# A change to a kernel

A Trainium2 kernel in raw Bass for eight cores. Each change is traced through the code before it is run; then its result is given, and at the end why.

## The inputs

From the reference program:

~~~python
D_MODEL = 1024
BATCH = 1
SEQ = 2048
DEPTH = 1
MIX_WIDTH = D_MODEL
HGRN_WIDTH = D_MODEL // 2
HGRN_EXPAND = 128
HGRN_HEADS = HGRN_WIDTH // HGRN_EXPAND
HGRN_DV = HGRN_WIDTH // HGRN_HEADS
HGRN_CHUNK = 64
FOX_WIDTH = MIX_WIDTH - HGRN_WIDTH
FOX_HEAD_DIM = 64
FOX_HEADS = FOX_WIDTH // FOX_HEAD_DIM
Q_BLOCK = 128
D_FF = 4 * D_MODEL
NORM_EPS = 1e-6
SPLIT_SIZES = (HGRN_WIDTH, HGRN_WIDTH, HGRN_WIDTH, HGRN_WIDTH,
               FOX_WIDTH, FOX_WIDTH, FOX_WIDTH, FOX_HEADS)
IN_COLS = sum(SPLIT_SIZES)
SPLIT_POINTS = tuple(int(v) for v in np.cumsum(SPLIT_SIZES)[:-1])
kernel_name = "hymba_hgrn2_fox_hybrid"
_drawn_inputs = setup_inputs
def setup_inputs(seed: int = 0) -> dict:
    key = jax.random.key(seed)
    ks = jax.random.split(key, 12)
    f32 = jnp.float32
    x = jax.random.normal(ks[0], (BATCH, SEQ, D_MODEL), f32)
    lower_bounds = 0.1 * jax.random.normal(ks[1], (DEPTH, HGRN_WIDTH), f32)
    norm1_w = 1.0 + 0.02 * jax.random.normal(ks[2], (DEPTH, D_MODEL), f32)
    w_in = jax.random.normal(ks[3], (DEPTH, D_MODEL, IN_COLS), f32) * D_MODEL ** -0.5
    fox_f_bias = jax.random.uniform(ks[4], (DEPTH, FOX_HEADS), f32, minval=0.0, maxval=3.0)
    q_norm_w = 1.0 + 0.02 * jax.random.normal(ks[5], (DEPTH, FOX_HEAD_DIM), f32)
    k_norm_w = 1.0 + 0.02 * jax.random.normal(ks[6], (DEPTH, FOX_HEAD_DIM), f32)
    hgrn_norm_w = 1.0 + 0.02 * jax.random.normal(ks[7], (DEPTH, HGRN_DV), f32)
    w_out = jax.random.normal(ks[8], (DEPTH, MIX_WIDTH, D_MODEL), f32) * MIX_WIDTH ** -0.5
    norm2_w = 1.0 + 0.02 * jax.random.normal(ks[9], (DEPTH, D_MODEL), f32)
    w_up = jax.random.normal(ks[10], (DEPTH, D_MODEL, D_FF), f32) * D_MODEL ** -0.5
    w_down = jax.random.normal(ks[11], (DEPTH, D_FF, D_MODEL), f32) * D_FF ** -0.5
    return {"x": x, "lower_bounds": lower_bounds, "norm1_w": norm1_w, "w_in": w_in,
            "fox_f_bias": fox_f_bias, "q_norm_w": q_norm_w, "k_norm_w": k_norm_w,
            "hgrn_norm_w": hgrn_norm_w, "w_out": w_out, "norm2_w": norm2_w,
            "w_up": w_up, "w_down": w_down}
def setup_inputs(seed=0):
    import zlib
    import numpy as np
    out = dict(_drawn_inputs(seed))
    spreads = {}
    factors = {'q_norm_w': 8.0, 'k_norm_w': 8.0, 'hgrn_norm_w': 6.681, 'norm2_w': 3.372}
    for name, (base, spread) in spreads.items():
        noise = np.random.default_rng([zlib.crc32(name.encode()), seed]).standard_normal(out[name].shape)
        drawn = base * np.exp(spread * noise) if base else spread * noise
        out[name] = __import__('jax').numpy.asarray(drawn.astype(out[name].dtype))
    for name, factor in factors.items():
        out[name] = (out[name] * factor).astype(out[name].dtype)
    return out
~~~

## The kernel

This version passes the check below. Parts that the changes do not touch are left out, as marked.

~~~python
from contextlib import ExitStack
import concourse.bass as bass
from concourse import mybir
F32 = mybir.dt.float32
F32R = mybir.dt.float32r
ALU = mybir.AluOpType
ACT = mybir.ActivationFunctionType
AX = mybir.AxisListType
CORES = 8
P = 128
BANK = 512
S = 2048
DM = 1024
DT = DM // P
TT = S // P
OWN = TT // CORES
EARLIER = TT - OWN
HH = 4
# ... lines 19 to 47 left out
LAST = TT - 2
JOBS = [(g, n) for g in (HQ, HG, FQ, HF0, FK, FV) for n in range(OWN)] + [(g, n) for n in range(OWN, LAST) for g in (FK, FV)]
JOBS += [(g, n) for g in (FK, FV) for n in range(LAST, TT)] + [(HI, n) for n in range(OWN)]
# ... lines 51 to 67 left out
ROWS = [(0, part) for part in range(PARTS)] + [(1, part) for part in range(PARTS // 2, PARTS)]
# ... lines 69 to 124 left out
        self.within, self.q_decayed = sb("within", [P, HH, OWN, P]), sb("q_decayed", [P, HH, OWN * P])
# ... lines 126 to 270 left out
class WithinOwn:
# ... lines 272 to 428 left out
    def pe_levels(self, pe, h, chunk):
        n, t = OWN * h + chunk, slice(chunk * P, (chunk + 1) * P)
        pe.wait_ge(self.ql_done, 8 * h + 8)
        pe.wait_ge(self.kl_done, 8 * h + 8)
        pe.wait_ge(self.masked_done, n)
        for lvl in range(LV):
            m = self.nc.tensor.matmul(self.level_ps[:, lvl, :], self.kl[:, lvl, t], self.ql[:, lvl, t], start=True, stop=True)
        m.then_inc(self.a_ready, 1)
# ... lines 437 to 449 left out
class HeadKeys:
# ... lines 451 to 454 left out
    def load_queries(self, sp, h):
        pair, dims = h // 2, slice(h % 2 * FD, (h % 2 + 1) * FD)
        src = self.q_in.rearrange("(part pair) p t -> pair p part t", part=2)[pair][dims]
        for half in range(2):
            sp.dma_start(self.q[half * FD:(half + 1) * FD].bitcast(F32), src).then_inc(self.q_loaded, 16)
    def load(self, sp, h, cols=slice(0, S)):
        pair, dims = h // 2, slice(h % 2 * FD, (h % 2 + 1) * FD)
        for part in range(2):
            sp.dma_start(self.kst[part * FD:(part + 1) * FD, cols].bitcast(F32),
                         self.k_in[part * FH // 2 + pair][dims, cols]).then_inc(self.kst_loaded, 16)
def first_pass(nc, c, ctx, block, tiles, arena, head_keys, inp, q_out, k_out, v_out, cum_out):
# ... lines 466 to 471 left out
    misc = c.banks[:, VALUE_BANKS[LAST][1]]
    within = WithinOwn(nc, c, ctx, arena, level_ps, small_ps, misc[:, LAST_AT:LAST_AT + HH * OWN], kdt,
                       arena.late("p_last", [P, HH, OWN]))
# ... lines 475 to 498 left out
    def turns_at(n):
        if n >= LAST:
            return (TURNS + n - 1,)
        return (TURNS + n - 2, TURNS + n - 1) if n % 2 else ()
    def part_of(n):
        h, part = divmod(n - OWN, 3)
        return (h, part) if h < HH else (None, None)
    @block.sync
    def _(sp):
# ... lines 508 to 544 left out
        for n in range(OWN, LAST):
# ... lines 546 to 551 left out
        store_turn(TURNS + LAST - 1)
# ... lines 553 to 559 left out
        store_turn(TURNS + LAST)
        tiles.load(sp, SECOND)
        load_group(sp, c, inp["weights"], HF, (2, 3))
        store_v(LAST)
# ... lines 564 to 569 left out
    def _(pool):
# ... lines 571 to 615 left out
        for n in range(OWN, TT):
            h, part = part_of(n)
            if part in (0, 1):
                within.pool_keys(pool, h, (within.FIRST, within.SECOND)[part])
# ... lines 620 to 623 left out
    def _(act):
# ... lines 625 to 690 left out
        for n in range(OWN, TT):
            h, part = part_of(n)
# ... lines 693 to 695 left out
            if part == 0:
                within.act_exponents(act, h, within.FIRST)
            elif part == 1:
# ... lines 699 to 705 left out
            if part == 2:
                within.act_key(act, h)
            if part == 2 and h + 1 < HH:
# ... lines 709 to 721 left out
    def _(dve):
# ... lines 723 to 862 left out
        for n in range(OWN, TT):
            h, part = part_of(n)
            if part == 0:
                within.dve_sums(dve, h)
            if part in (0, 1):
                within.dve_differences(dve, h, (within.FIRST, within.SECOND)[part])
# ... lines 869 to 872 left out
            if part in (0, 1):
                within.dve_queries(dve, h, (within.FIRST, within.SECOND)[part])
            done = (h, 0) if part == 2 else ((n - OWN) // 3 - 1, 1) if n >= OWN + 3 and (n - OWN) % 3 == 0 else None
            if done:
                within.dve_masked(dve, *done)
            if n == TT - 1:
                cut_lo(nc, dve, c, HI, (0, 1))
            norm_heads(FK, n)
            for r in turns_at(n):
                low_turn(r)
            if done:
                within.dve_within(dve, *done)
            if n < LAST:
                value(n)
        tiles.cut_lo(dve, TT)
        cut_lo(nc, dve, c, HI, (2, 3))
        value(LAST)
        low_turn(TURNS + TT - 1)
        value(TT - 1)
        gate_biased()
        tiles.cut_lo(dve, TT + 1)
        gate_sums()
        cut_lo(nc, dve, c, HF, (0,))
        inputs(0)
        cut_lo(nc, dve, c, HF, (1,))
        tiles.cut_lo(dve, SECOND)
        dve.wait_ge(gl_pe, 1)
        within.dve_last(dve)
        gate_padded()
        cut_lo(nc, dve, c, HF, (2,))
        inputs(1)
        cut_lo(nc, dve, c, HF, (3,))
        within.dve_states(dve)
    @block.tensor
    def _(pe):
        def job(g, n, ds=range(DT)):
            j = JOB[(g, n)]
            if ds[0] == 0 and LEFT[j] is not None:
                pe.wait_ge(c.acc_free, LEFT[j] + 1)
            if g == FV:
                m = tiles.product_halves(pe, c, [c.banks[:, bank, 0:cols.stop - cols.start] for bank, cols in zip(VALUE_BANKS[n], VALUE_COLS)],
                                         g, n, n == 0, ds)
            else:
                m = tiles.product(pe, c, acc[j], g, n + TT if g == HI else n, n == 0, ds)
            if ds[-1] == DT - 1:
                m.then_inc(c.acc_ready, 1)
        def turn(r):
            pe.wait_ge(normed_done, r + 1)
            if r >= 2:
                pe.wait_ge(turn_out, r - 1)
            for pair in range(PAIRS):
                at = slice(pair * P, (pair + 1) * P)
                m = nc.tensor.transpose(turn_ps[:, r % 2, at], normed[:, r % 2, at], c.ident[:])
            m.then_inc(turn_ready, 1)
        def gate_products():
            pe.wait_ge(gl_dve, 5)
            within.pe_last(pe)
            nc.tensor.matmul(misc[:, 0:P], later[:], gate[:].rearrange("p h n -> p (h n)"), start=True, stop=False)
            nc.tensor.matmul(misc[:, 0:P], c.ones[:], sums_ex[:].rearrange("p h n -> p (h n)"), start=False, stop=True).then_inc(gl_pe, 1)
        pe.wait_ge(c.pool_made, 4)
        for _ in range(WARMING):
            nc.tensor.matmul(turn_ps[:, 0, 0:P], c.ones[:], c.ones[:], start=True, stop=True)
        for g, k in PAIR_ORDER[:PAIRS * (FK + 1)]:
            for n in range(OWN):
                job(g, n, range(2 * k, 2 * k + 2))
            if (g, k) == (FQ, 2):
                pe.wait_ge(c.pool_made, 13)
                pe.wait_ge(c.acc_free, JOB[(HQ, 0)] + 1)
                within.turn_tokens(pe, 0)
            elif (g, k) == (HF0, 1):
                pe.wait_ge(c.acc_free, JOB[(HQ, 1)] + 1)
                within.turn_tokens(pe, 1)
            elif (g, k) == (HF0, PAIRS - 1):
                turn(0)
            elif (g, k) == (FK, 1):
                turn(1)
        pe.wait_ge(ff_ready, 1)
        job(FV, 0)
        job(FV, 1, range(DT // 2))
        turn(TURNS)
        pe.wait_ge(f_step, 2)
        within.turn_tokens(pe, OWN)
        job(FV, 1, range(DT // 2, DT))
        pe.wait_ge(f_step, 4)
        within.turn_tokens(pe, OWN + 1)
# ... lines 958 to 975 stand in the diff
        job(FV, TT - 1, range(DT // 2))
        turn(TURNS + TT - 1)
        job(FV, TT - 1, range(DT // 2, DT))
        job(HI, 0)
        job(HI, 1, range(DT // 2))
        gate_products()
        job(HI, 1, range(DT // 2, DT))
        pe.wait_ge(c.acc_free, len(JOBS) - 1)
        tiles.product(pe, c, c.banks[:, 0], HF, SECOND, True, range(DT // 4))
        pe.wait_ge(gl_dve, 6)
        nc.tensor.transpose(misc[:, P:2 * P], cb[:], c.ident[:]).then_inc(gl_pe, 1)
        tiles.product(pe, c, c.banks[:, 0], HF, SECOND, True, range(DT // 4, DT // 2))
        pe.wait_ge(c.acc_free, len(JOBS))
        within.pe_states(pe)
ST_RING = 3
STEPS = 2 * FH
MIXES = [[(t, d) for d in (4, 5, 6)] for t in (0, 1)] + [[(t, d) for d in range(4)] for t in (1, 0)] + [[(0, 7), (1, 7)]]
QUARTERS = [(t, k) for k in range(CW) for t in range(OWN)]
USES = [(kind, h, r) for h in range(FH - 1) for kind in ("score", "turn") for r in range(PIECES)]
USES += [("mix", 0, 0), ("score", FH - 1, 0), ("score", FH - 1, 1), ("mix", 0, 1)] + [("score", FH - 1, r) for r in range(2, PIECES)]
USES += [("turn", FH - 1, k) for k in range(PIECES)]
USES += [("mix", 0, j) for j in (2, 3, 4)] + [("quarter", 0, j) for j in range(len(QUARTERS))]
USE = {use: i for i, use in enumerate(USES)}
def second_pass(nc, c, ctx, block, tiles, arena, head_keys, inp, v_in, cum_in, out):
    def sb(name, shape, dt=F32, over=None, skip=0):
        return arena.put("a_" + name, shape, dt, over=over and "a_" + over, skip=skip)
    def sem(name):
        return ctx.enter_context(nc.semaphore("a_" + name))
    f, lnf = sb("f", [P, BANK]), sb("lnf", [P, BANK])
    key, v = sb("key", [P, 2, BANK]), sb("v", [P, 2, BANK])
    lnf_hi, lnf_lo = sb("lnf_hi", [P, 2, BANK], F32R), sb("lnf_lo", [P, 2, BANK], F32R)
    kd = sb("kd", [P, BANK])
    kst, q, kst_loaded, q_loaded = head_keys.kst, head_keys.q, head_keys.kst_loaded, head_keys.q_loaded
    v_raw, vcat = sb("v_raw", [P, TT, 2, FD]), sb("vcat", [P, TT, 2, FD], F32R)
    cb_own = sb("cb_own", [P, 1, BANK])
    cb = sb("cb", [P, 1, S])
    pt_hi, pt_lo = sb("pt_hi", [P, 2, BANK], F32R), sb("pt_lo", [P, 2, BANK], F32R)
    ot = sb("ot", [P, OWN * P])
    p = sb("p", [P, OWN * S])
    low = sb("low", [P, OWN, PARTS])
    total, recip = sb("total", [P, FH, OWN]), sb("recip", [P, FH, OWN])
    rec_ss, rec_rstd = sb("rec_ss", [P, OWN, HH]), sb("rec_rstd", [P, OWN, HH])
    ss, rstd_sq = sb("ss", [P, OWN, CW]), sb("rstd_sq", [P, OWN])
    first, between = sb("first", [1, 2, BANK], over="p", skip=4 * (ROW_AT[1] + S)), sb("between", [P, HH])
    x = arena.put("a_x", [P, OWN, DM], over="x_raw")
    mt_hi, mt_lo = (arena.put("a_mt_" + n, [P, OWN, DT, P], F32R, over="x_" + n) for n in ("hi", "lo"))
    u_hi, u_lo = (arena.put("a_u_" + n, [P, 2, HT, OWN * P], F32R, over="x_" + n) for n in ("hi", "lo"))
    y, yw = arena.put("a_y", [P, OWN, DM], over="kst"), sb("yw", [P, OWN, DM], over="vcat")
    w2, mix = sb("w2", [P, DM], over="v_raw"), sb("mix", [P, OWN, BANK], over="v_raw", skip=4 * DM)
    ht_hi, ht_lo = sb("ht_hi", [P, DT, OWN * P], F32R, over="key"), sb("ht_lo", [P, DT, OWN * P], F32R, over="lnf_hi")
    relu, junk = sb("relu", [P, 2, BANK], over="f"), sb("junk", [P, BANK], over="kd")
    c.w_hi.append(sb("w_hi2", [P, DT, BANK], F32R, over="p"))
    c.w_lo.append(sb("w_lo2", [P, DT, BANK], F32R, over="cb"))
    acc = [c.banks[:, k] for k in range(2)]
    o_ps, e_ps, state_ps = (c.banks[:, k] for k in range(2, 5))
    st = [c.banks[:, 5 + k] for k in range(ST_RING)]
    rec_ps = {1: e_ps, 0: state_ps}
    out_ps = {(0, 0): acc[0], (1, 0): acc[1], (1, 1): e_ps, (0, 1): state_ps}
    up_ps = [o_ps, *(st[USE[("quarter", 0, j)] % ST_RING] for j in (1, 2, 3))]
    sig_done, f_step, f_done, key_done, ln_done, lnf_hi_done, lnf_lo_done, e_ready, e_done, kd_done, state_done, v_done = (
        sem(n) for n in ("sig_done", "f_step", "f_done", "key_done", "ln_done", "lnf_hi_done", "lnf_lo_done", "e_ready",
                         "e_done", "kd_done", "state_done", "v_done"))
    (cb_loaded, own_loaded, sums_masked, v_loaded, v_hi, v_cut, s_ready, scored, p_ready, t_ready, t_hi, t_lo, pv_done, o_copied,
     fold_ready, folded, recip_done, fin) = (sem(n) for n in (
         "cb_loaded", "own_loaded", "sums_masked", "v_loaded", "v_hi", "v_cut", "s_ready", "scored", "p_ready", "t_ready",
         "t_hi", "t_lo", "pv_done", "o_copied", "fold_ready", "folded", "recip_done", "fin"))
    first_done, carried, total_ready, total_read, newer_read = (sem(n) for n in (
        "first_done", "carried", "total_ready", "total_read", "newer_read"))
    (s0_done, s1_done, rec_ready, rec_squared, rec_summed, rec_root, mixed, mt_ready, mt_hi_done, mt_lo_done, x_in, w2_in, added,
     weighed, squared, rstd_step, h_ready, ht_hi_done, ht_lo_done, relu_done, sq_done, u_hi_done, u_lo_done, down_last, out_ready,
     out_stored) = (sem(n) for n in (
         "s0_done", "s1_done", "rec_ready", "rec_squared", "rec_summed", "rec_root", "mixed", "mt_ready", "mt_hi_done", "mt_lo_done",
         "x_own_in", "w2_in", "added", "weighed", "squared", "rstd_step", "h_ready", "ht_hi_done", "ht_lo_done", "relu_done",
         "sq_done", "u_hi_done", "u_lo_done", "down_last", "out_ready", "out_stored"))
    def probabilities(qt, at, end):
        return p[:, ROW_AT[qt] + at:ROW_AT[qt] + end]
    def turn_blocks(k):
        if k < BOTH:
            return [(qt, BETWEEN + 1 + 2 * k + j) for j in range(2) for qt in range(OWN)]
        return [(0, HT * (k - BOTH) + j) for j in range(HT)]
# ... lines 1056 to 1307 left out
    def _(dve):
# ... lines 1309 to 1324 left out
        def score(h, *rs):
            for r in rs:
                qt, part = ROWS[r]
                at, end = part * BANK, (part + 1) * BANK
# ... lines 1329 to 1335 left out
                if r % PARTS:
                    dve.wait_ge(scored, PIECES * h + r)
                    start = low[:, qt, part - 1:part]
                dve.wait_ge(s_ready, PIECES * h + r + 1)
                nc.vector.tensor_tensor_reduce(out=probabilities(qt, at, end), in0=ring("score", h, r)[:],
                                               in1=cb_own[:, 0] if r == BOTH else cb[:, 0, at:end],
                                               scale=1.0, scalar=start, op0=ALU.add, op1=ALU.min,
                                               accum_out=low[:, qt, part:part + 1]).then_inc(scored, 1)
# ... lines 1344 to 1348 left out
        def finish(h):
# ... lines 1350 to 1352 left out
            two = o_ps[:, OWN * P:2 * OWN * P].rearrange("p (j part e) -> p j part e", part=2, e=FD)
# ... lines 1354 to 1515 left out
    def _(pe):
# ... lines 1517 to 1559 left out
        def scores(h, *rs):
            for r in rs:
                qt, part = ROWS[r]
                at, end = part * BANK, (part + 1) * BANK
# ... lines 1564 to 1580 left out
        def values(h, *ks):
            for k in ks:
# ... lines 1583 to 1587 left out
                if k < BOTH:
                    for j in range(2):
                        for part in (pt_hi, pt_lo):
                            m = nc.tensor.matmul(o_ps[:, 0:OWN * P], vcat[:, blocks[OWN * j][1]].rearrange("p two e -> p (two e)"),
                                                 part[:, k % 2, j * OWN * P:(j + 1) * OWN * P],
                                                 start=k == 0 and j == 0 and part is pt_hi, stop=False, skip_group_check=True)
                else:
                    for j, (_, key_tile) in enumerate(blocks):
                        for part, half in ((pt_hi, 0), (pt_lo, 0), (pt_hi, 1)):
                            m = nc.tensor.matmul(o_ps[0:FD, 0:P], vcat[:, key_tile, half, :], part[:, k % 2, j * P:(j + 1) * P],
# ... lines 1598 to 1859 left out
~~~

## The check

Each version is built for the chip and then run in the instruction-level simulator with its race detector on. The run must end, and the outputs must be finite and agree with the reference within bounds. A version can fail by a data race, a semaphore race, a deadlock, NaN or inf, wrong values, a read of memory that it has not written, or a refusal by the build. The simulator fills memory that was never written with NaN and refuses most reads of bytes that still belong to an earlier tile. The race detector takes semaphore waits and drains, with what follows from them, as order. Queue order serves between TensorE's matmuls and transposes, except in the row-tile case below; on another engine it does not order a compute instruction's write after an earlier compute instruction's read, whatever the distance. It also counts as data races, when nothing orders them, two engines on one PSUM bank and 32-partition quadrant, reads included; two matmuls from different row tiles of one tiling mode into one bank and quadrant; and two Pool instructions in which different Q7 cores both read or both write the same 16 partitions, the cores being counted from each operand's start partition. A wait on an engine's compute instruction covers its earlier compute instructions. Most reads of SBUF or PSUM bytes last written under another tensor's name are refused, padding included.

## Change 1, to the kernel above

~~~diff
--- before.py
+++ after.py
@@ -958,18 +958,20 @@
         for n in range(OWN, LAST):
             h, part = part_of(n)
             job(FK, n)
+            if part == 0 and h >= 1:
+                within.pe_levels(pe, h - 1, 1)
             for r in turns_at(n):
                 turn(r)
             if part == 2:
                 within.pe_levels(pe, h, 0)
                 within.pe_key(pe, h)
             job(FV, n)
-            if part == 2:
-                within.pe_levels(pe, h, 1)
         for n in range(LAST, TT):
             if n == TT - 1:
                 pe.wait_ge(within.kdt_done, HH)
             job(FK, n)
+            if n == LAST:
+                within.pe_levels(pe, HH - 1, 1)
             turn(TURNS + n - 1)
         job(FV, LAST)
         pe.wait_ge(within.masked_done, OWN * HH)
~~~

### Trace

1. Hunk by hunk.
 - Added after `job(FK, n)` in the `range(OWN, LAST)` loop: `pe_levels(pe, h - 1, 1)` when `part == 0 and h >= 1`.
 - Removed after `job(FV, n)`: `pe_levels(pe, h, 1)` when `part == 2`.
 - Added in the `range(LAST, TT)` loop: `pe_levels(pe, HH - 1, 1)` after `job(FK, LAST)`.
 - Touched: PSUM `level_ps`, reads of `kl` and `ql`, waits on `ql_done`, `kl_done`, `masked_done`, increments of `a_ready`. No shape or allocation changes.

2. Is every level product still issued once, in order? OWN = 2, LAST = 14, HH = 4.
 - `part_of(n)` gives n=2 (0,0), 4 (0,2), 5 (1,0), 8 (2,0), 11 (3,0), 13 (3,2).
 - Chunk 0 runs at n=4, 7, 10, 13. Chunk 1 now runs at n=5 for head 0, n=8 for head 1, n=11 for head 2 and n=14 for head 3.
 - At n=2, h=0, so `h >= 1` keeps h-1 = -1 out. The order is (0,0), (0,1), (1,0), ..., (3,1), so `a_ready` still counts to 8 with the same meaning per value.

3. Do the waits in the moved call close?
 - `pe.wait_ge(self.ql_done, 8 * h + 8)` and the `kl_done` wait were already met by chunk 0 of the same head.
 - `masked_done >= n` is 1 for (0,1) and 7 for (3,1). DVE sets `done = (h, 0)` at part 2, so `dve_masked(0, 0)` runs in its n=4 iteration and (3,0) in n=13. Both precede chunk 1 on either side.

4. Can the consumer of chunk 1 deadlock?
 - DVE at n=5 has `done = ((5-2)//3 - 1, 1)` = (0,1). `dve_masked(0, 1)` stands before `norm_heads(FK, 5)`.
 - PE does FK 5, levels (0,1), then turns. FK 5 does not need its own norm.
 - At n=14, `done` is (3,1), again before `norm_heads(FK, 14)`. PE does FK 14, levels (3,1), then `turn(TURNS + 13)`. No cycle here.

5. Does FK n+1 now depend on something DVE does only after seeing the moved `a_ready`?
 - `job` waits `acc_free >= LEFT[j] + 1`. An earlier job's release comes at latest with `value(4)` for FK 5, in DVE's n=4 iteration, if DVE makes those releases; the incrementing lines are left out.
 - FK 5 also reads a cut x tile. The only left-out place in DVE's loop is lines 869 to 872, before `dve_queries`; the loop is followed by `tiles.cut_lo(dve, TT)`. A cut placed there precedes the overwrite of `ql` for the next head, the natural place for a wait on `a_ready`.
 - `dve_sums` and `dve_differences` come earlier, but `pe_levels` reads only `kl` and `ql`. Their bodies are left out, and so is the ACT and Pool work around tile n. No cycle follows from printed lines.

6. Do the turns still close with the level product in front of them?
 - n=5 gives `turns_at` = (TURNS+3, TURNS+4), and n=14 gives TURNS+13. The preceding level product requires only `masked_done` from the previous DVE iteration, so the `normed_done` and `turn_out` producers stay unblocked by it.

7. Could the next head overwrite `ql` or `kl` while the later product reads them?
 - Before the change DVE reached `dve_queries(1, FIRST)` before `dve_masked(0, 1)`, and it had waited for FV 4, which preceded levels (0,1). That wait never covered the levels.
 - A passing order therefore needed a wait beyond FV 4's, most directly on `a_ready`, whose value 2 still means levels (0,1). The body is left out. A guard through FK 5's `acc_ready` would be broken by the move. Pool's guard is not printed.

8. Is there a bank conflict or overwrite in `level_ps`?
 - The `masked_done` wait keeps (h,1) behind the mask read of (h,0), and (h+1,0) behind that of (h,1).
 - FV and FK jobs now stand between the two chunks. They use `VALUE_BANKS` and `acc`. Earlier FK and FV jobs already ran while DVE could be reading levels, for example FV 4 beside `dve_masked(0, 0)`.
 - FK 14 had no mask wait before, while `dve_masked(3, 1)` could still be pending, so sharing the level bank would already have collided. FV 15 stays behind `pe.wait_ge(within.masked_done, OWN * HH)`, and levels (3,1) is issued before that wait, so 8 is reachable.

9. Does `pe_key` lose anything? It stays after levels (h,0), and the next `pe_key` still follows levels (h,1). `kdt_done >= HH` at n=15 depends on keys issued by n=13, so it closes.

10. Weighing. The riskiest access is the later read of `ql` and `kl` by chunk 1 during the next head's start. The order of `dve_queries` before `dve_masked`, with `a_ready` counts unchanged, supports an explicit guard. The remaining doubt is a hidden wait on ACT or Pool that forms a cycle with FK n+1. The forecast is a pass.

Verdict before the run: it passes the check (chance of passing: 80 in 100).

### Result

The version passed the check.

## Why change 1 passed

A near version deadlocked:

~~~text
DeadlockException: Deadlock detected!
simulate(): machine quiescent with 5 timeline(s) still parked — deadlock:
  Core 0: DVE is stuck at I-1806 (EventSemaphore, just before kernel.py:400): r_a_ready (Sem152) is 7 and must be >= 8. Everything found on this core that adds to it has run; PE I-3411 (Matmult, kernel.py:435) is the last in program order.
  Core 0: SP is stuck at I-271 (DMACopy, kernel.py:511): p_turn_out (Sem178) is 15 and must be >= 16. DVE I-1812 (TensorTensor, kernel.py:768) would add 1, but comes 4 instructions after I-1806, where DVE is stuck; 2 more instructions would add to it.
[cut]
~~~

From that version to this one:

~~~diff
--- before.py
+++ after.py
@@ -971,4 +971,6 @@
                 pe.wait_ge(within.kdt_done, HH)
             job(FK, n)
+            if n == LAST:
+                within.pe_levels(pe, HH - 1, 1)
             turn(TURNS + n - 1)
         job(FV, LAST)
~~~

The easiest break is head 3. Moving chunk 1 to the next head's `part == 0` works for heads 0 to 2, at n=5, 8 and 11. At n=14, `divmod(12, 3)` gives head 4, so `part_of` returns `(None, None)`, and that loop stops before LAST anyway. The line that keeps it right is `within.pe_levels(pe, HH - 1, 1)` under `if n == LAST:`.

The near version lacks only those two lines. Its message says `r_a_ready` "is 7 and must be >= 8", with everything found that adds to it already run. Seven is the four chunk 0 calls plus three chunk 1 calls. DVE at n=14 has `done` = (3, 1), so the stuck wait is likely the one in `dve_masked`. SP lacks a `turn_out` count that DVE would add four instructions later.

Placement holds too. The call waits for `masked_done` 7, given by `dve_masked(3, 0)` in DVE's n=13 iteration. It stands before `pe.wait_ge(within.masked_done, OWN * HH)`, which needs 8 and hence this product. The counting rule comes from the code: each call adds one to `a_ready`. The guards for reuse of `ql` and `kl` are left out, so the code shown does not prove them. The passing run shows no race on them.

On a chip. No chip run of this version is shown, and a pass in the simulator leaves that open.

The trace in hindsight. The forecast was right. Step 2 decided it by counting eight level products in unchanged order, (3,1) at n=14. Steps 3, 4 and 8 put that call after `masked_done` 7 and before the wait for 8. Recounted, these hold, as do the turns in step 6.



Step 5 rested on left-out releases and a supposed cut in the unprinted lines. Step 7 inferred the guard on `ql` without seeing it and left Pool's guard open. Step 8 argued bank separation from earlier overlaps, without the bank numbers. The pass settles these doubts for the checker: no cycle through the tile cuts, no unordered overwrite of `ql` or `kl`, no bank conflict. It does not show which unprinted wait does the guarding.

To carry over. When a product is delayed from one loop trip to a later head's trip, count its semaphore increments over all heads and check that the last head, which has no following head, gets its own call before the first wait that depends on it.
